# A change to a kernel

A Trainium2 kernel in raw Bass. Each change is traced through the code before it is run; then its result is given, and at the end why.

## The inputs

From the reference program:

~~~python
D_MODEL = 1024
BATCH = 1
SEQ = 1024
DEPTH = 2
N_A = DEPTH // 2
N_B = DEPTH - N_A
N_HEADS = 16
HEAD_DIM = D_MODEL // N_HEADS
CONV_WIDTH = 3
D_FF = ((8 * D_MODEL // 3 + 255) // 256) * 256
DILATED_GROUPS = ((128, 1), (512, 4), (2048, 16))
BLOCK = 128
EPS = 1e-6
kernel_name = "yoco_shortconv_dilated_alibi_trunk"
_drawn_inputs = setup_inputs
def setup_inputs(seed: int = 0) -> dict:
    key = jax.random.key(seed)
    ks = jax.random.split(key, 12)
    f32 = jnp.float32
    nrm = lambda k, shape, fan_in: jax.random.normal(k, shape, f32) * (fan_in ** -0.5)
    return {
        "x": jax.random.normal(ks[0], (BATCH, SEQ, D_MODEL), f32),
        "norm_g": 1.0 + 0.05 * jax.random.normal(ks[1], (DEPTH, 4, D_MODEL), f32),
        "conv_in_w": nrm(ks[2], (N_A, D_MODEL, 3 * D_MODEL), D_MODEL),
        "conv_w": nrm(ks[3], (N_A, CONV_WIDTH, D_MODEL), CONV_WIDTH),
        "conv_out_w": nrm(ks[4], (N_A, D_MODEL, D_MODEL), D_MODEL),
        "kv_norm_g": 1.0 + 0.05 * jax.random.normal(ks[5], (D_MODEL,), f32),
        "kv_w": nrm(ks[6], (D_MODEL, 2 * D_MODEL), D_MODEL),
        "q_w": nrm(ks[7], (N_B, D_MODEL, D_MODEL), D_MODEL),
        "o_w": nrm(ks[8], (N_B, D_MODEL, D_MODEL), D_MODEL),
        "ffn_in_w": nrm(ks[9], (DEPTH, D_MODEL, 2 * D_FF), D_MODEL),
        "ffn_out_w": nrm(ks[10], (DEPTH, D_FF, D_MODEL), D_FF),
    }
def setup_inputs(seed=0):
    import zlib
    import numpy as np
    out = dict(_drawn_inputs(seed))
    spreads = {}
    factors = {}
    for name, (base, spread) in spreads.items():
        noise = np.random.default_rng([zlib.crc32(name.encode()), seed]).standard_normal(out[name].shape)
        drawn = base * np.exp(spread * noise) if base else spread * noise
        out[name] = __import__('jax').numpy.asarray(drawn.astype(out[name].dtype))
    for name, factor in factors.items():
        out[name] = (out[name] * factor).astype(out[name].dtype)
    return out
~~~

## The kernel

This version passes the check below. Parts that the changes do not touch are left out, as marked.

~~~python
from contextlib import ExitStack
import numpy as np
import concourse.bass as bass
from concourse import mybir
F32 = mybir.dt.float32
F32R = mybir.dt.float32r
BF16 = mybir.dt.bfloat16
F16 = mybir.dt.float16
I32 = mybir.dt.int32
ALU = mybir.AluOpType
ACT = mybir.ActivationFunctionType
P = 128
HALF = 512
# ... lines 14 to 20 left out
PHASES = ("norm0", "conv_in", "conv_out", "norm1", "up0", "down0", "norm2",
          "attn", "oturn", "oproj", "norm3", "up1", "down1", "norm4")
# ... lines 23 to 25 left out
SUM_OF = {0: 0, 1: 3, 4: 1, 5: 2}
# ... lines 27 to 29 left out
DOWN_SLOTS = {"down0": (1, 2, 0), "down1": (2, 1, 0)}
CT3, CB22, CB11, CB21, CT2, CT1, CT4 = range(7)
CONV_SUM = {CT3: 0, CB22: 3, CT2: 2, CT1: 1}
CONV_RAW = {CB11: (0, 0), CB21: (0, 1), CT4: (1, 1)}
CONV_BANKS = (4, 5, 6, 7, 0, 1, 2, 3)
# ... lines 35 to 40 stand in the diff
MIXED = (M6, M5, M1, M7, M2)
class DownPlan:
    def __init__(self, pairs):
        n = self.pairs = pairs
# ... lines 45 to 53 left out
        self.at = {pm: q for q, pm in enumerate(rounds)}
# ... lines 55 to 96 left out
    def sums(self, q):
# ... lines 98 to 100 left out
        self.sem = sem
        self.start = {}
        total = CREDIT
        for ph in PHASES:
            self.start[ph] = total
            total += per_phase.get(ph, 0)
    def at(self, phase, count):
        return self.sem, count + self.start[phase]
def trunk(nc, x, norm_g, conv_in_w, conv_w, conv_out_w, kv_norm_g, kv_w, q_w, o_w,
          ffn_in_w, ffn_out_w, out):
    _, SEQ, D = x.shape
    TT = SEQ // P
# ... lines 113 to 115 left out
    HT = TT // 2
    HD = 64
# ... lines 118 to 123 left out
    QN = plan.count
# ... lines 125 to 128 left out
    for ph in PHASES:
# ... lines 130 to 132 left out
    with ExitStack() as ctx:
        sem = lambda name: ctx.enter_context(nc.semaphore(name))
        keep = lambda name, shape, dt=F32: ctx.enter_context(nc.sbuf_tensor(name, [P, *shape], dt))
# ... lines 136 to 138 left out
        square1 = keep("square1", [TT])
        square2 = keep("square2", [TT])
        mean0 = keep("mean0", [TT])
        mean1 = keep("mean1", [TT])
        mean2 = keep("mean2", [TT])
        rstd1 = keep("rstd1", [TT])
# ... lines 145 to 153 left out
        def at(kb, name, shape, dt=F32):
            return nc.alloc_sbuf_tensor_at(name, [P, *shape], dt, offset=base + int(kb * KB))
# ... lines 156 to 165 left out
        acc_tile = [at(24 + 4 * t if t < HT else 196 + 4 * (t - HT), f"acc_tile{t}", [D])
                    for t in range(TT)]
        resid = at(112, "resid", [TT, D])
# ... lines 169 to 178 left out
        xn = at(152, "xn", [2, D])
        y_lo_start = at(152, "y_lo_start", [KT // 2, SEQ], F32R)
        sums = at(152, "sums", [4, HALF])
        w_first = [at(168 + 8 * i, f"w_first{i}", [2, CHUNK], F32R) for i in range(SPLIT_RING)]
# ... lines 183 to 188 stand in the diff
        xr = at(196, "xr", [KT // 2, HALF])
        t3 = at(204, "t3", [KT // 2, HALF])
        g_pre = at(212, "g_pre", [D])
# ... lines 192 to 200 left out
        g_post = at(216, "g_post", [D])
# ... lines 202 to 232 left out
        def acc_half(t, j):
            return acc_tile[t][:, j * HALF:(j + 1) * HALF]
        psum = ctx.enter_context(nc.psum_tensor("banks", [P, 8, HALF], F32))
# ... lines 236 to 250 left out
        spilled, stored = sem("spilled"), sem("stored")
        k_stacked = [sem(f"k_stacked{e}") for e in range(2)]
        q_stacked = [sem(f"q_stacked{e}") for e in range(2)]
        def signal(name, **per_phase):
            return Signal(sem(name), per_phase)
# ... lines 256 to 268 left out
        down_done = signal("down_done", **of_down(QN))
# ... lines 270 to 289 left out
        sq1_done = signal("sq1_done", **with_post)
# ... lines 291 to 311 left out
        mix_done = signal("mix_done", conv_out=TT, oproj=TT, down0=TT, down1=TT)
# ... lines 313 to 321 left out
        up_lo = signal("up_lo", **of_products)
        u2_done = signal("u2_done", **of_sets)
        u3_done = signal("u3_done", **of_sets)
        c22_done = signal("c22_done", **of_sets)
        c21_done = signal("c21_done", **of_sets)
        c12_done = signal("c12_done", **of_sets)
        c11_done = signal("c11_done", **of_sets)
        v_sum_done = signal("v_sum_done", **of_sets)
        hid1_done = signal("hid1_done", **of_ffn)
        hid2_done = signal("hid2_done", **of_ffn)
        mix_made = signal("mix_made", up0=5 * FT // 2, up1=5 * FT // 2)
# ... lines 333 to 338 stand in the diff
        c22_sum = signal("c22_sum", **of_down(HT))
        t3_done = signal("t3_done", **of_blocks)
        t3_lo_done = signal("t3_lo_done", **of_blocks)
# ... lines 342 to 359 left out
        left_gained = signal("left_gained", **of_down(HT))
        mean0_done = signal("mean0_done", conv_out=TT, oproj=TT, **of_down(HT))
        mean1_done = signal("mean1_done", **with_post)
        x_new = signal("x_new", **with_left)
        rstd1_done = signal("rstd1_done", **with_post)
# ... lines 365 to 436 left out
                eng.wait_ge(*chunk_done.at(ph, HT * (group + 1)))
        def up_bank(k):
            return UP_BANKS[k % 8]
# ... lines 440 to 445 stand in the diff
        def token_block(m, part):
            whole = (x_hi, x_lo)[part]
            if m in (CT2, CT1, CT3):
# ... lines 449 to 467 left out
        CONV_TAKEN = {CT3: u3_done, CB22: c12_done, CB11: s1_done, CB21: c11_done, CT2: u2_done, CT1: c22_done,
                      CT4: c21_done}
# ... lines 470 to 482 left out
        LAG = {"norm0": (0, 0, 0, 2), "norm1": (1, 2, 3, 5), "norm2": (1, 2, 3, 5),
               "norm3": (1, 2, 3, 5), "norm4": (1, 0, 0, 0)}
        AFTER = {"norm1": "conv_out", "norm2": "down0", "norm3": "oproj", "norm4": "down1"}
# ... lines 486 to 495 left out
        def tile_finished(eng, ph, p, i):
            if i < HT - 1:
                eng.wait_ge(*down_tile.at(ph, (HT - 1) * plan.ends.index(p) + i + 1))
            else:
                eng.wait_ge(*down_done.at(ph, plan.last[p] + 1))
# ... lines 501 to 529 left out
        SCORE, PROB, OUT, TURN, PROJ = 0, 2, 4, 5, 6
# ... lines 531 to 541 left out
        def _(sp):
# ... lines 543 to 693 left out
            sp.wait_ge(*up_lo.at("conv_in", PRODUCTS * (CSETS - 1)))
# ... lines 695 to 700 left out
            def load_projection(pos, g):
                col = g * (2 * P) + (pos // 3) * P
                src = (kv_w, kv_w, q_w[0])[pos % 3]
# ... lines 704 to 766 left out
                load_row_block("oproj", o_w[0], c)
            stack_queries((0, PAIRS - 1), 1)
            for c in range(HT, 2 * KT):
                if c == KT:
# ... lines 771 to 782 stand in the diff
                  pv_done, o_turned)
            def weights(n, ph, moving=0):
                pe.wait_ge(*lo_ready.at(ph, moving + n))
            def half_product(w_of, out_bank, h, hook=None):
                passes = [(w, a, k) for w, a in ((0, x_hi), (0, x_lo), (1, x_hi))
                          for k in range(KT)]
                for i, (w, a, k) in enumerate(passes):
                    mm = pe.matmul(bank(out_bank), w_of[:, w, k * P:(k + 1) * P],
                                   a[:, k, h * HALF:(h + 1) * HALF],
                                   start=(i == 0), stop=(i == len(passes) - 1))
                    if i == len(passes) - 1:
                        mm.then_inc((chunk_done if h else half_done).sem, 1)
# ... lines 795 to 820 left out
            def turn_tile(ph, t, src):
# ... lines 822 to 824 left out
                for k in range(KT):
                    mm = pe.transpose(psum[:, b + k // 4, (k % 4) * P:(k % 4 + 1) * P],
                                      src[:, k, :], ident[:])
                mm.then_inc(xt_turned.sem, 1)
            def turn(ph, t):
# ... lines 830 to 835 left out
                if ph in OF_MIXER:
                    if t < HT:
                        pe.wait_ge(*mix_done.at(AFTER[ph], 2 * ((t + 1) % 2) + 2))
                    elif t < HT + 2:
                        pe.wait_ge(*mix_first.at(AFTER[ph], TT))
                    elif t == HT + 2:
                        pe.wait_ge(*mix_done.at(AFTER[ph], TT))
# ... lines 843 to 846 left out
                elif ph == "norm2" and t < 2:
                    pe.wait_ge(*c21_sum.at("down0", 2 * t + 2))
                    pe.wait_ge(*c22_part.at("down0", 2 * t + 2))
                elif ph == "norm2" and HT <= t < HT + 2:
                    pe.wait_ge(*c22_sum.at("down0", 2 * (t - HT) + 2))
                turn_tile(ph, t, xn_tile(ph, t))
            def turn_output(t):
# ... lines 854 to 861 left out
                for k in range(KT):
                    mm = pe.transpose(psum[:, b + k // 4, (k % 4) * P:(k % 4 + 1) * P],
                                      by_tile(resid[:, t, :])[:, k, :], ident[:])
                mm.then_inc(xt_turned.sem, 1)
            def turn_lead(j):
# ... lines 867 to 870 left out
                for t in range(many):
                    for k in range(2):
                        mm = pe.transpose(lead_banks(j)[:, t, k, :],
                                          by_tile(resid[:, t0 + t, :])[:, 2 * q + k, :], ident[:])
                mm.then_inc(lead_turned.sem, 1)
            token_rows = {"conv_out": (lambda k: y_hi[:, k], y_lo_rows),
                          "oproj": (lambda k: x_hi[:, k], lambda k: x_lo[:, k])}
            def tile_chunk(ph, norm_ph, c, t):
# ... lines 879 to 904 left out
                for i, (a, w, k) in enumerate(passes):
                    mm = pe.matmul(bank(token_bank(ph, half, t)), a(2 * q + k)[:, t * P:(t + 1) * P],
# ... lines 907 to 941 left out
            def conv_set_product(n, p):
# ... lines 943 to 953 left out
                for i, (a, b, q) in enumerate(passes):
                    mm = pe.matmul(bank(CONV_BANKS[k % 8]), conv_part(p, a)[:, q * P:(q + 1) * P],
# ... lines 956 to 965 left out
            def up_product(ph, norm_ph, n, p):
                pe.wait_ge(*up_lo.at(ph, PRODUCTS * n + p + 1))
                if n == 0:
                    if p == 0:
                        pe.wait_ge(*t3_lo_done.at(norm_ph, HT))
                        pe.wait_ge(*mix_done.at(AFTER[norm_ph], HT + 1))
                    elif p == 1:
                        pe.wait_ge(*xl_ready.at(norm_ph, HT))
                        pe.wait_ge(*mix_done.at(AFTER[norm_ph], HT + 2))
# ... lines 975 to 987 left out
                for i, (a, b, q) in enumerate(passes):
                    mm = pe.matmul(bank(b_out), up_part(ph, p, a)[:, q * P:(q + 1) * P],
                                   block(RIGHT_OF[p], b)[:, q, :],
                                   start=(i == 0), stop=(i == len(passes) - 1))
                mm.then_inc(up_done.sem, 1)
            def up_half(ph, norm_ph, p, h):
                pe.wait_ge(*up_lo.at(ph, p + 1))
# ... lines 995 to 1002 left out
                for i, (a, b, q) in enumerate(passes):
                    mm = pe.matmul(bank(up_bank(p))[:, cols], up_part(ph, p, a)[:, q * P:(q + 1) * P],
                                   block(RIGHT_OF[p], b)[:, q, cols],
                                   start=(i == 0), stop=(i == len(passes) - 1))
                if h:
                    mm.then_inc(up_done.sem, 1)
# ... lines 1009 to 1040 left out
            def down_layer(ph, norm_ph, turning):
# ... lines 1042 to 1058 left out
                def tile_product(q, i):
# ... lines 1060 to 1063 left out
                        bank_free(q, i)
                    side = down_part(ph, q)
                    passes = ((0, 0), (0, 1), (1, 0))
                    for j, (a, b) in enumerate(passes):
# ... lines 1068 to 1089 stand in the diff
            def project(r, i):
                moving, fixed = r
                pos, i = i // PER_HALF, i % PER_HALF
                part, h = ORDER[pos]
                c = 3 * fixed + part
                if i == 0:
                    if h == 0:
                        pe.wait_ge(*lo_ready.at("attn", moving * 3 + (c + 1)))
                    done = moving * 2 + 2 * fixed
                    if pos == 0:
                        pe.wait_ge(*q_lo_done.at("attn", done - 1))
                    elif pos == 1:
                        pe.wait_ge(*q_lo_done.at("attn", done))
                    elif pos in (2, 4):
                        pe.wait_ge(*k_lo_done.at("attn", done + pos // 2))
                    else:
                        pe.wait_ge(*vv_lo.at("attn", done + pos // 2))
                n, k = i // KT, i % KT
                w, a = ((0, x_hi), (0, x_lo), (1, x_hi))[n]
                mm = pe.matmul(bank(PROJ + pos % 2), w_split(chunk0["attn"] + c)[:, w, k * P:(k + 1) * P],
                               a[:, k, h * HALF:(h + 1) * HALF],
                               start=(i == 0), stop=(i == PER_HALF - 1))
                if i == PER_HALF - 1:
                    mm.then_inc((chunk_done if h else half_done).sem, 1)
            def turn_values(r, h, b=PROJ + 1):
# ... lines 1115 to 1118 left out
                for j in range(4):
                    mm = pe.transpose(psum[:, b, j * P:(j + 1) * P],
                                      att["v_t"][:, j * P:(j + 1) * P], ident[:])
                mm.then_inc(v_turned.sem, 1)
            def attend(a, s0, s1, filled, last=False):
                moving, fixed = a
                steps = moving * STEPS + fixed * STEPS
                def scores(s):
# ... lines 1127 to 1130 left out
                    if i % 4 == 0:
                        halves = moving * 2 + (2 * pair + 1 + i // 4)
                        pe.wait_ge(q_stacked[e], halves * 32)
# ... lines 1134 to 1136 left out
                    for lo in range(0, n_keys, HALF):
                        hi = min(lo + HALF, n_keys)
                        for n in range(2):
                            mm = pe.matmul(psum[:, b + lo // HALF, 0:hi - lo],
# ... lines 1141 to 1143 left out
                    mm.then_inc(s_done.sem, 1)
                def turn_probs(s):
# ... lines 1146 to 1151 left out
                    for j in range(i + 1):
                        mm = pe.transpose(psum[:, b + j // 4, (j % 4) * P:(j % 4 + 1) * P],
                                          att["scores"][:, s % 2, j * P:(j + 1) * P], ident[:])
                    mm.then_inc(p_turned.sem, 1)
                def outputs(s):
# ... lines 1157 to 1161 left out
                    for j in range(i + 1):
                        mm = pe.matmul(psum[:, OUT, 0:2 * P].rearrange("p (n q) -> p n q", n=2),
# ... lines 1164 to 1166 left out
                    mm.then_inc(pv_done.sem, 1)
# ... lines 1168 to 1219 left out
            def project_first(pos, i):
# ... lines 1221 to 1235 left out
                mm = pe.matmul(bank(PROJ + pos % 2),
# ... lines 1237 to 1239 left out
                if i == PER_HALF - 1:
                    mm.then_inc((chunk_done if h else half_done).sem, 1)
# ... lines 1242 to 1250 left out
            for n in range(2):
                mm = pe.matmul(psum[:, SCORE, 0:P], att["q_stack"][:, 0, 0:P],
                               att["k_stack"][:, 0, n, 0:P], start=(n == 0), stop=(n == 1))
            mm.then_inc(s_done.sem, 1)
# ... lines 1255 to 1265 left out
        def _(act):
# ... lines 1267 to 1271 left out
            def prepare(n, moving=0):
# ... lines 1273 to 1284 left out
                elif n == chunk0["attn"] + 1:
                    act.wait_ge(*down_done.at("down0", QN - 2))
                elif n == chunk0["attn"] + 2:
                    act.wait_ge(*down_done.at("down0", QN))
# ... lines 1289 to 1316 left out
            def x_again(t):
                act.dma_start(resid[:, t, :], x_spill[t]).then_inc(x_in[t], 16)
            def first_square(ph, t):
                token_finished(act, ph, 0, t)
                square(bank(token_bank(ph, 0, t)), square0[:, t:t + 1], sq0_done, ph)
# ... lines 1322 to 1336 left out
            def sums_high(ph, t, i):
                m, src = ((T1_X, in_rows(xr, t)), (T2_X, in_rows(t3, t)), (T4_X, t4_tile[:]))[i]
                act.wait_ge(*chunk_done.at(AFTER[ph], 2 * KT))
# ... lines 1340 to 1350 stand in the diff
                if p in RAW_OF:
                    part, inner = RAW_OF[p]
                    act.wait_ge(up_in[n % 2], 32 * (layer * (FT // 2) + n // 2 + 1))
                    src = raw_up[n % 2][:, part, inner * HALF:(inner + 1) * HALF]
                else:
                    act.wait_ge(*summed.at(ph, 4 * n + SUM_OF[p] + 1))
                    src = weight_sum(SUM_OF[p])
# ... lines 1358 to 1371 left out
                act.copy(up_part(ph, p, 0), src).then_inc(up_hi.sem, 1)
# ... lines 1373 to 1381 left out
            def output_square(ph, t):
                token_finished(act, AFTER[ph], 1, t)
                square(bank(token_bank(AFTER[ph], 1, t)), square1[:, t:t + 1], sq1_done, ph)
                last_square.append(sq1_done.at(ph, t + 1))
# ... lines 1386 to 1490 left out
            def left_scaled(ph, t):
                m = left(mixed(ph, t))
                act.wait_ge(*mix_done.at(AFTER[ph], t + 1))
                act.wait_ge(*rstd1_done.at(ph, t + 1))
                act.activation(m, m, ACT.Copy, scale=rstd1[:, t:t + 1]).then_inc(mix_scaled.sem, 1)
            def second_square(ph, t):
                if ph == "norm0":
                    act.wait_ge(x_in[t], 16)
                else:
                    if t < with_left.get(ph, 0):
                        act.wait_ge(*x_new.at(ph, t + 1))
# ... lines 1502 to 1578 left out
            conv_in()
            act.dma_start(g_post[:], row(norm_g[0, 1])).then_inc(post_in, 16)
            token_product("conv_out", "norm1", 0)
            def split_high(ph, q):
# ... lines 1583 to 1589 stand in the diff
                    act.wait_ge(*dve_sum.at(ph, plan.sums(q)))
                act.copy(down_part(ph, q)[:, 0], down_raw[q % len(DOWN_AT)][:]) \
                    .then_inc(down_hi.sem, 2)
            def up_layer(ph, norm_ph, down):
                act.wait_ge(*x_new_right.at(norm_ph, TT))
                act.dma_start(g_post[:], row(norm_g[0 if ph == "up0" else 1, 3])) \
                    .then_inc(post_in, 16)
                def third_gated(n):
                    act.wait_ge(*c21_done.at(ph, n + 1))
                    act.activation(third_gate[:], third_gate[:], ACT.Silu).then_inc(silu1_done.sem, 1)
                for k in range(PRODUCTS * FT):
# ... lines 1601 to 1616 left out
                    elif p == 6:
                        act.wait_ge(*c22_done.at(ph, n + 1))
# ... lines 1619 to 1621 left out
            def down_layer(ph, norm_ph):
                pre = norm_ph == "norm2"
                def take_m3(i):
                    tile_finished(act, ph, M3, i)
                    act.copy(acc_half(HT + i, 1), bank(down_bank(False, i))).then_inc(m3_taken.sem, 1)
                def take_m5(i):
                    tile_finished(act, ph, M5, i)
                    act.activation(acc_half(i, 0), bank(down_bank(True, i)), ACT.Copy, scale=-1.0) \
                        .then_inc(m5_taken.sem, 1)
                def take_m1(i):
# ... lines 1632 to 1634 left out
                    act.copy(acc_half(i, 0), bank(down_bank(False, i))).then_inc(m1_taken.sem, 1)
                def first_square(t):
                    act.wait_ge(*c11_sum.at(ph, t + 1))
                    act.wait_ge(*c12_sum.at(ph, t + 1))
                    square(acc_tile[t][:], square1[:, t:t + 1], sq1_done, norm_ph)
                    last_square.append(sq1_done.at(norm_ph, t + 1))
                def left_square(i):
                    act.wait_ge(*c21_sum.at(ph, i + 1))
                    square(acc_half(HT + i, 0), square0[:, HT + i:HT + i + 1], sq0_done, ph)
# ... lines 1644 to 1650 stand in the diff
                    act.activation(acc_tile[t][:], resid[:, t, :], ACT.Copy, scale=rstd2[:, t:t + 1]) \
                        .then_inc(xn_first.sem, 1)
                for q in range(DOWN_RING, QN):
                    split_high(ph, q)
                    for t in range(HT):
# ... lines 1656 to 1665 left out
                        if pre and q == 63 + t:
                            second_square(norm_ph, t)
                        if pre and q == 66 + t:
# ... lines 1669 to 1671 left out
                        if pre and q == (72, 73, 74, 75)[t]:
                            high_part(norm_ph, t)
                    if pre and q == 73:
                        prepare(chunk0["attn"])
                if pre:
                    prepare(chunk0["attn"] + 1)
                for i in range(HT + 2):
                    if i < HT:
                        right_square(i)
                    if pre and i == HT + 1:
                        high_part(norm_ph, HT)
                    if pre and 0 <= i - 2 < HT:
                        second_square(norm_ph, HT + i - 2)
                if pre:
                    for t in range(HT + 1, TT - 1):
                        high_part(norm_ph, t)
            up_layer("up0", "norm1", "down0")
            down_layer("down0", "norm2")
            act.dma_start(x_spill.rearrange("t p d -> p t d"), resid[:]).then_inc(spilled, 16)
            def project(r, pos, order=ORDER):
# ... lines 1692 to 1706 left out
                else:
# ... lines 1708 to 1710 left out
                    act.activation(att["q_parts"][:, 0], bank(b), ACT.Copy,
                                   scale=-float(HD) ** -0.5).then_inc(q_hi_done.sem, 1)
# ... lines 1713 to 1718 left out
            def attend(a, s0, s1, filled, last=False):
# ... lines 1720 to 1741 left out
                if last:
                    project((0, fixed), 5)
                    for s in range(STEPS):
# ... lines 1745 to 1751 left out
                        if s == HT + 1:
                            act.dma_start(g_post[:, HALF:], row(norm_g[1, 1, HALF:])).then_inc(post_in, 16)
# ... lines 1754 to 1766 left out
                    act.dma_start(g_post[:, 0:HALF], row(norm_g[1, 1, 0:HALF])).then_inc(post_in, 16)
# ... lines 1768 to 1786 left out
            def exponentials(steps, s, last=False):
# ... lines 1788 to 1790 left out
                act.activation(att["scores"][:, s % 2, 0:n], att["scores"][:, s % 2, 0:n],
                               ACT.Exp, bias=neg_max[:, s % 2:s % 2 + 1], scale=-1.0,
                               accum_out=den[:, s % 2:s % 2 + 1]).then_inc(exp_done.sem, 1)
# ... lines 1794 to 1812 left out
            attend((0, PAIRS - 1), 0, STEPS, 0, True)
            token_product("oproj", "norm3", KT - 2)
            up_layer("up1", "norm3", "down1")
            down_layer("down1", "norm4")
# ... lines 1817 to 1823 stand in the diff
                  lead_lo, k_lo_done, q_lo_done, vv_lo, max_done, pl_done, sum_done,
                  rden_done, o_done, t_sum_done, t_lo_done, conv_summed)
            f32 = lambda a: a.bitcast(F32)
            def prepare(n, moving=0):
# ... lines 1828 to 1878 left out
            def sums_low(ph, t, i):
                m, src = ((T1_X, in_rows(xr, t)), (T2_X, in_rows(t3, t)), (T4_X, t4_tile[:]))[i]
# ... lines 1881 to 1891 left out
            def take_output(ph, half, t):
                norm_ph = {"conv_out": "norm1", "oproj": "norm3"}[ph]
                if half:
                    dve.wait_ge(*sq1_done.at(norm_ph, t + 1))
# ... lines 1896 to 1899 left out
                dve.tensor_tensor(dst, by_tile(bank(token_bank(ph, half, t))),
                                  by_tile(g_post[:, cols * HALF:(cols + 1) * HALF]),
                                  ALU.mult).then_inc((mix_done if half else mix_first).sem, 1)
            def right_added(ph, t):
                dve.wait_ge(*mix_done.at(AFTER[ph], t + 1))
                dve.wait_ge(*rstd1_done.at(ph, t + 1))
                x_tile = right(by_tile(resid[:, t, :]))
                dve.scalar_tensor_tensor(out=x_tile, in0=right(mixed(ph, t)),
                                         scalar=rstd1[:, t:t + 1], in1=x_tile,
                                         op0=ALU.mult, op1=ALU.add).then_inc(x_new_right.sem, 1)
            def whole_added(ph, t):
                dve.wait_ge(*mix_done.at(AFTER[ph], t + 1))
                if ph in OF_MIXER:
                    dve.wait_ge(*mix_first.at(AFTER[ph], t + 1))
                dve.wait_ge(*rstd1_done.at(ph, t + 1))
                if ph in OF_MIXER:
                    dve.wait_ge(x_in[t], 32 if ph == "norm1" else 48)
                dve.scalar_tensor_tensor(out=by_tile(resid[:, t, :]), in0=mixed(ph, t),
                                         scalar=rstd1[:, t:t + 1], in1=by_tile(resid[:, t, :]),
                                         op0=ALU.mult, op1=ALU.add).then_inc(x_new_right.sem, 1)
# ... lines 1920 to 1931 left out
            def up_low(ph, k):
                n, p = divmod(k, PRODUCTS)
                if p in RAW_OF:
                    part, inner = RAW_OF[p]
                    src = raw_up[n % 2][:, part, inner * HALF:(inner + 1) * HALF]
                else:
                    src = weight_sum(SUM_OF[p])
# ... lines 1939 to 2300 left out
            def up_layer(ph, down):
# ... lines 2302 to 2316 left out
                for k in range(PRODUCTS * FT):
# ... lines 2318 to 2336 left out
                    elif p == 5:
# ... lines 2338 to 2340 left out
                        dve.tensor_tensor(second_up[:], first_up[:], product_of(5), ALU.add) \
                           .then_inc(u2_done.sem, 1)
                        dve.wait_ge(*u2_done.at(ph, n + 1))
                        dve.wait_ge(*hid1_done.at(ph, n))
                        dve.tensor_tensor(third_gate[:], second_up[:], product_of(0), ALU.add) \
                           .then_inc(u3_done.sem, 1)
# ... lines 2347 to 2349 left out
                        dve.tensor_tensor(second_up[:], second_up[:], product_of(1), ALU.add) \
                           .then_inc(c12_done.sem, 1)
                        dve.wait_ge(*u3_done.at(ph, n + 1))
                        dve.tensor_tensor(gate2[:], third_gate[:], product_of(4), ALU.add) \
                           .then_inc(c22_done.sem, 1)
                    elif p == 6:
                        dve.wait_ge(*u2_done.at(ph, n + 1))
                        if n < FT - 1:
                            dve.tensor_tensor(first_up[:], first_up[:], product_of(3), ALU.add) \
                               .then_inc(c11_done.sem, 1)
                        dve.wait_ge(*up_done.at(ph, k + 1))
                        dve.wait_ge(*c22_done.at(ph, n + 1))
                        dve.tensor_tensor(third_gate[:], third_gate[:], product_of(6), ALU.add) \
                           .then_inc(c21_done.sem, 1)
                        if n == FT - 1:
                            dve.tensor_tensor(first_up[:], first_up[:], product_of(3), ALU.add) \
                               .then_inc(c11_done.sem, 1)
# ... lines 2367 to 2371 left out
            def down_layer(ph, norm_ph):
                pre = norm_ph == "norm2"
# ... lines 2374 to 2379 left out
                def sum_c11(i):
                    tile_finished(dve, ph, M7, i)
                    dve.wait_ge(*m1_taken.at(ph, i + 1))
                    dve.tensor_tensor(acc_half(i, 0), bank(down_bank(True, i)), acc_half(i, 0), ALU.add) \
                       .then_inc(c11_sum.sem, 1)
                def add_m2(i):
                    tile_finished(dve, ph, M2, i)
                    dve.wait_ge(*m4_added.at(ph, i + 1))
                    dve.tensor_tensor(acc_half(HT + i, 0), bank(down_bank(True, i)), acc_half(HT + i, 0), ALU.add) \
# ... lines 2389 to 2391 left out
                    dve.tensor_tensor(acc_half(HT + i, 1), acc_half(HT + i, 1), bank(down_bank(True, i)), ALU.subtract) \
                       .then_inc(c22_part.sem, 1)
                def sum_c22(i):
                    tile_finished(dve, ph, M6, i)
                    dve.wait_ge(*c22_part.at(ph, i + 1))
                    dve.tensor_tensor(acc_half(HT + i, 1), bank(down_bank(False, i)), acc_half(HT + i, 1), ALU.add) \
                       .then_inc(c22_sum.sem, 1)
                def gain_first(t):
                    dve.wait_ge(*sq1_done.at(norm_ph, t + 1))
                    dve.tensor_tensor(acc_tile[t][:], acc_tile[t][:], g_post[:], ALU.mult) \
                       .then_inc(mix_done.sem, 1)
                def gain_right(i):
                    dve.wait_ge(*sq1_done.at(norm_ph, HT + i + 1))
                    dve.wait_ge(*left_gained.at(ph, i + 1))
                    dve.tensor_tensor(acc_half(HT + i, 1), acc_half(HT + i, 1), g_post[:, HALF:], ALU.mult) \
                       .then_inc(mix_done.sem, 1)
                for q in range(DOWN_RING, QN):
# ... lines 2409 to 2412 left out
                    for t in range(HT):
# ... lines 2414 to 2421 left out
                        if q == 62 + t:
                            right_added(norm_ph, t)
                        if pre and q == (73, 74, 75, 76)[t]:
# ... lines 2425 to 2430 stand in the diff
                        sum_c22(i + 1)
                    if i < HT:
                        gain_right(i)
                    if 0 <= i - 1 < HT:
                        whole_added(norm_ph, HT + i - 1)
                    if pre and i == 1:
                        prepare(chunk0["attn"] + 1)
                    if pre and i >= 2 and i - 2 < HT - 2:
                        normed(norm_ph, HT + i - 2)
                if pre:
# ... lines 2441 to 2445 left out
            up_layer("up0", "down0")
            down_layer("down0", "norm2")
# ... lines 2448 to 2454 left out
            def window_counts(n):
                window, dilation = DILATED_GROUPS[n]
                this = rest if n else count
                if dilation == 1:
                    table(dve.tensor_scalar(this, dist, float(window), None, ALU.is_le))
                else:
# ... lines 2461 to 2463 left out
                    if window < SEQ:
                        table(dve.scalar_tensor_tensor(out=this, in0=dist, scalar=float(window),
                                                       in1=this, op0=ALU.is_le, op1=ALU.mult))
# ... lines 2467 to 2523 left out
            def negated_scores(steps, s, last=False):
# ... lines 2525 to 2528 left out
                dve.tensor_tensor_reduce(
# ... lines 2530 to 2532 left out
                    accum_out=neg_max[:, s % 2:s % 2 + 1]).then_inc(max_done.sem, 1)
# ... lines 2534 to 2645 left out
        def _(pool):
# ... lines 2647 to 2741 left out
            def left_added(ph, t):
                pool.wait_ge(*mix_scaled.at(ph, t + 1))
                x_tile = left(by_tile(resid[:, t, :]))
                pool.tensor_tensor(x_tile, x_tile, left(mixed(ph, t)), ALU.add).then_inc(x_new.sem, 1)
            def sums_low(ph, t, i):
                m, src = ((T1_X, in_rows(xr, t)), (T2_X, in_rows(t3, t)), (T4_X, t4_tile[:]))[i]
                pool.wait_ge(*tc_hi_done.at(ph, HIGHED[ph].index((t, i)) + 1))
                pool.tensor_tensor(in_block(m, 1, t), src, in_block(m, 0, t).bitcast(F32),
                                   ALU.subtract).then_inc(tc_lo_done.sem, 1)
            def down_layer(ph, norm_ph):
                pre = norm_ph == "norm2"
                def sum_c12(i):
                    pool.wait_ge(*m3_taken.at(ph, i + 1))
                    pool.wait_ge(*m5_taken.at(ph, i + 1))
                    pool.tensor_tensor(acc_half(i, 1), acc_half(HT + i, 1), acc_half(i, 0), ALU.add) \
                        .then_inc(c12_sum.sem, 1)
                def gain_left(i):
                    t = HT + i
                    pool.wait_ge(*sq0_done.at(ph, i + 1))
                    pool.tensor_scalar(mean0[:, t:t + 1], square0[:, t:t + 1], 1.0 / D, EPS,
                                       ALU.mult, ALU.add).then_inc(mean0_done.sem, 1)
                    pool.tensor_tensor(acc_half(t, 0), acc_half(t, 0), g_post[:, 0:HALF], ALU.mult) \
                        .then_inc(left_gained.sem, 1)
                def whole_root(i):
                    t = HT + i
                    pool.wait_ge(*sq1_done.at(norm_ph, t + 1))
                    pool.wait_ge(*mean0_done.at(ph, i + 1))
                    pool.tensor_scalar(mean1[:, t:t + 1], square1[:, t:t + 1], 1.0 / D,
                                       mean0[:, t:t + 1], ALU.mult, ALU.add).then_inc(mean1_done.sem, 1)
                    root(mean1, rstd1, t, mean1_done, rstd1_done, norm_ph)
                pool.wait_ge(post_in, 16 * (2 if pre else 5))
                for q in range(QN):
                    for t in range(HT):
                        if q == 25:
                            sum_c12(t)
                        if q == 60 + t:
                            inverse_root(square1, mean1, rstd1, t, sq1_done, mean1_done, rstd1_done,
# ... lines 2779 to 2781 left out
                        if pre and q == 65 + t:
                            inverse_root(square2, mean2, rstd2, t, sq2_done, mean2_done, rstd2_done,
                                         norm_ph)
                    if pre and q == 8:
                        build_gains()
                    if pre and q in (72, 73):
# ... lines 2788 to 2797 stand in the diff
                layer = 0 if ph == "up0" else 1
                a11, a12 = (raw_up[n % 2][:, 0, i * HALF:(i + 1) * HALF] for i in range(2))
                a21, a22 = (raw_up[n % 2][:, 1, i * HALF:(i + 1) * HALF] for i in range(2))
# ... lines 2801 to 2803 left out
                for i, (out_, a, b, op) in enumerate((
# ... lines 2805 to 2808 left out
                    if n:
                        pool.wait_ge(*up_lo.at(ph, PRODUCTS * (n - 1) + (1, 5, 6, 2)[i]))
# ... lines 2811 to 2816 left out
            def conv_t3_sum():
# ... lines 2818 to 2821 left out
                done = 0
                for k in range(KT // 2):
                    for out_, a, b, op in ((t_sum(CT3), *parts[0], ALU.subtract),
# ... lines 2825 to 2827 left out
                        done += 1
                        pool.wait_ge(*t3_sum_done.at("conv_in", done))
# ... lines 2830 to 2856 left out
            pool.wait_ge(*down_lo.at("down0", 2 * QN))
# ... lines 2858 to 2889 left out
~~~

## The check

Each version is built for the chip and then run in the instruction-level simulator with its race detector on. The run must end, and the outputs must be finite and agree with the reference within bounds. A version can fail by a data race, a semaphore race, a deadlock, NaN or inf, wrong values, a read of memory that it has not written, or a refusal by the build. The simulator fills memory that was never written with NaN and refuses most reads of bytes that still belong to an earlier tile.

## Change 1, to the kernel above

~~~diff
--- before.py
+++ after.py
@@ -35,6 +35,7 @@
 CONV_PLAIN = 6
 M3, M5, M1, M4, M7, M2, M6 = range(7)
 DOWN_RING = 3
+BY_TILE = {"down0": 2, "down1": 6}
 DOWN_AT = (144, 148, 152, 156, 8, 12, 16, 20, 40, 44)
 SECOND_AT = (194, 212, 214, 160, 162, 164, 166)
 SECOND_LAST = 3
@@ -183,6 +184,8 @@
         w_second = [at((168, 176, 0)[i], f"w_second{i}", [2, CHUNK], F32R) for i in range(SPLIT_RING)]
         w_third = [at(kb, f"w_third{i}", [2, CHUNK], F32R) for i, kb in enumerate((152, 8))]
         down_split = at(168, "down_split", [DOWN_RING, 2, 2, HALF], F32R)
+        down_last = at(48, "down_last", [BY_TILE["down1"], 2, 2, HALF], F32R)
+        last_gained = at(8, "last_gained", [HALF])
         up_split = at(168, "up_split", [PRODUCTS, 2, HALF], F32R)
         junk = at(192, "junk", [D], BF16)
         t4_tile = at(194, "t4_tile", [KT // 2, P])
@@ -333,6 +336,7 @@
         down_lo = signal("down_lo", **of_down(2 * QN))
         dve_sum = signal("dve_sum", **of_down(plan.sums(QN - 1)))
         m4_added = signal("m4_added", **of_down(HT))
+        end_done = signal("end_done", norm4=2 * HT)
         c11_sum = signal("c11_sum", **of_down(HT))
         c21_sum = signal("c21_sum", **of_down(HT))
         c22_part = signal("c22_part", **of_down(HT))
@@ -440,6 +444,8 @@
         def up_part(ph, p, part):
             return up_split[:, UP_SLOTS[ph][p], part, :]
         def down_part(ph, q):
+            if ph == "down1" and q >= QN - BY_TILE[ph]:
+                return down_last[:, q - (QN - BY_TILE[ph])]
             return down_split[:, DOWN_SLOTS[ph][q % DOWN_RING]]
         def weight_sum(i):
             return sums[:, i, :]
@@ -771,12 +777,16 @@
                     load_set("up1", 1, 0)
                 load_row_block("oproj", o_w[0], c)
             load_ffn(1)
-            for t in range(TT):
-                if t < HT:
-                    sp.wait_ge(*x_new.at("norm4", t + 1))
+            for t in range(HT):
+                sp.wait_ge(*x_new.at("norm4", t + 1))
                 sp.wait_ge(*x_new_right.at("norm4", t + 1))
                 sp.dma_start(out[0, t * P:(t + 1) * P, :], resid[:, t, :]).then_inc(stored, 16)
-            sp.wait_ge(stored, 16 * TT)
+            for t in range(HT, TT):
+                for j in range(2):
+                    sp.wait_ge(*end_done.at("norm4", 2 * (t - HT) + j + 1))
+                    sp.dma_start(out[0, t * P:(t + 1) * P, j * HALF:(j + 1) * HALF],
+                                 resid[:, t, j * HALF:(j + 1) * HALF]).then_inc(stored, 16)
+            sp.wait_ge(stored, 16 * (TT + HT))
         @program.tensor
         def _(pe):
             grant(pe, lead_turned, half_done, chunk_done, tok_done, down_done, down_tile, up_done, xt_turned, v_turned, s_done, p_turned,
@@ -1068,22 +1078,23 @@
                         mm = pe.matmul(bank(b_out), side[:, a, 0, i * P:(i + 1) * P], side[:, b, 1, :],
                                        start=(p in (M3, M5, M1, M2) and first and j == 0),
                                        stop=(last and j == len(passes) - 1), skip_group_check=True)
-                    if i == HT - 1 and q < QN - 2:
+                    if i == HT - 1 and q < QN - BY_TILE[ph]:
                         mm.then_inc(down_done.sem, 1)
                     elif i == HT - 1 and q == QN - 1:
-                        mm.then_inc(down_done.sem, 2)
+                        mm.then_inc(down_done.sem, BY_TILE[ph])
                     elif i < HT - 1 and last:
                         mm.then_inc(down_tile.sem, 1)
-                for q in range(QN - 2):
+                for q in range(QN - BY_TILE[ph]):
                     pe.wait_ge(*down_lo.at(ph, 2 * (q + 1)))
                     for i in range(HT):
                         tile_product(q, i)
                     for t in range(HT):
                         if turning and q == (69, 70, 72, 73)[t]:
                             turn(norm_ph, t)
-                pe.wait_ge(*down_lo.at(ph, 2 * QN))
                 for i in range(HT):
-                    for q in range(QN - 2, QN):
+                    for q in range(QN - BY_TILE[ph], QN):
+                        if i == 0:
+                            pe.wait_ge(*down_lo.at(ph, 2 * (q + 1)))
                         tile_product(q, i)
             up_layer("up0", "norm1")
             down_layer("down0", "norm2", True)
@@ -1340,11 +1351,11 @@
                 act.wait_ge(*tc_done.at(ph, summed_at(ph, t, i)))
                 act.copy(in_block(m, 0, t), src).then_inc(tc_hi_done.sem, 1)
             last_square = []
-            def square(src, sums, done, ph):
+            def square(src, sums, done, ph, scale=1.0):
                 if last_square:
                     act.wait_ge(*last_square[-1])
                 junk_out = junk[:, 0:src.shape[-1]] if len(src.shape) == 2 else by_tile(junk[:])
-                act.activation(junk_out, src, ACT.Square, accum_out=sums).then_inc(done.sem, 1)
+                act.activation(junk_out, src, ACT.Square, scale=scale, accum_out=sums).then_inc(done.sem, 1)
             def up_high(ph, k):
                 n, p = divmod(k, PRODUCTS)
                 layer = 0 if ph == "up0" else 1
@@ -1583,7 +1594,7 @@
                 up = ph.replace("down", "up")
                 if q < DOWN_RING:
                     act.wait_ge(*up_done.at(up, PRODUCTS * (FT - 1) + 2 * (q + 1)))
-                else:
+                elif q < QN - BY_TILE[ph] or ph == "down0":
                     act.wait_ge(*down_done.at(ph, q - DOWN_RING + 1))
                 down_landed(act, ph, q)
                 if plan.makes(q):
@@ -1644,7 +1655,8 @@
                     last_square.append(sq0_done.at(ph, i + 1))
                 def right_square(i):
                     act.wait_ge(*c22_sum.at(ph, i + 1))
-                    square(acc_half(HT + i, 1), square1[:, HT + i:HT + i + 1], sq1_done, norm_ph)
+                    square(acc_half(HT + i, 1), square1[:, HT + i:HT + i + 1], sq1_done, norm_ph,
+                           1.0 if pre else float(D) ** -0.5)
                     last_square.append(sq1_done.at(norm_ph, HT + i + 1))
                 def normed_first(t):
                     act.wait_ge(*rstd2_done.at(norm_ph, t + 1))
@@ -1817,7 +1829,7 @@
         @program.vector
         def _(dve):
             grant(dve, lo_ready, u_done, tap_done, ymul_done, yl_done, mix_first, mix_done, x_new_right,
-                  up_lo, u2_done, u3_done, c22_done, c21_done, c12_done, c11_done,
+                  up_lo, u2_done, u3_done, c22_done, c21_done, c12_done, c11_done, end_done,
                   v_sum_done, hid1_done, hid2_done, mix_made,
                   down_lo, dve_sum, m4_added, c11_sum, c21_sum, c22_part, c22_sum, t3_done, t3_lo_done, tc_done, tc_lo_dve, xn_ready,
                   xl_ready, table_step, bias_ready, slope_ready,
@@ -2425,6 +2437,27 @@
                             low_part(norm_ph, t)
                     if pre and q == 74:
                         prepare(chunk0["attn"])
+                def end_added(i, halves):
+                    t = HT + i
+                    dve.wait_ge(*rstd1_done.at(norm_ph, t + 1))
+                    dve.wait_ge(*mix_done.at(ph, t + 1))
+                    for j in halves:
+                        part = resid[:, t, j * HALF:(j + 1) * HALF]
+                        gained = last_gained[:] if j and i == HT - 1 else acc_half(t, j)
+                        dve.scalar_tensor_tensor(out=part, in0=gained, scalar=rstd1[:, t:t + 1], in1=part,
+                                                 op0=ALU.mult, op1=ALU.add).then_inc(end_done.sem, 1)
+                if not pre:
+                    for i in range(HT):
+                        sum_c22(i)
+                        if i == HT - 1:
+                            dve.wait_ge(*left_gained.at(ph, i + 1))
+                            dve.wait_ge(*c22_sum.at(ph, i + 1))
+                            dve.tensor_tensor(last_gained[:], acc_half(HT + i, 1), g_post[:, HALF:], ALU.mult) \
+                               .then_inc(mix_done.sem, 1)
+                        else:
+                            gain_right(i)
+                        end_added(i, (0, 1))
+                    return
                 sum_c22(0)
                 for i in range(HT + 2):
                     if i + 1 < HT:
@@ -2788,10 +2821,20 @@
                         scale_chunk(q - 72)
                 for i in range(HT):
                     gain_left(i)
+                def end_root(i):
+                    t = HT + i
+                    pool.wait_ge(*sq1_done.at(norm_ph, t + 1))
+                    pool.wait_ge(*mean0_done.at(ph, i + 1))
+                    pool.tensor_scalar(rstd1[:, t:t + 1], square1[:, t:t + 1], mean0[:, t:t + 1], -0.5,
+                                       ALU.add, ALU.pow).then_inc(rstd1_done.sem, 1)
+                if not pre:
+                    for i in range(HT):
+                        end_root(i)
+                    return
                 for i in range(HT + 2):
                     if i < HT:
                         whole_root(i)
-                    if pre and i >= 2:
+                    if i >= 2:
                         inverse_root(square2, mean2, rstd2, HT + i - 2, sq2_done, mean2_done,
                                      rstd2_done, norm_ph)
             def weight_sums(ph, n, which=(0, 1, 2, 3)):
~~~

### Trace

1. Hunks in order.
   - `BY_TILE` gives 2 rounds for down0 and 6 for down1.
   - `down_last` sits at 48, with 8 KiB per round (2*2*512*4), so 48 to 96. `last_gained` sits at 8 and takes 2 KiB.
   - A new signal `end_done` counts 2*HT = 8.
   - `down_part` sends the last six down1 rounds to `down_last`.
   - SP stores tiles 4..7 by halves.
   - PE runs the last six rounds tile by tile, and the final increment is 6.
   - `square` gains `scale`, and `split_high` drops a wait.
   - `right_square` scales by D^-0.5 for norm4, and `grant` adds `end_done`.
   - DVE gets a new tail, `end_added`. Pool gets a new tail, `end_root`.

2. Round count. D_FF is (2730+255)//256*256 = 2816. Seven products over 11 slices of 256 would give 77 rounds; `plan.count` is left out, but the schedule constants run to 76, which fits. QN = 77 is used below, so down1's tail is q = 71..76.

3. Do the `down_done` counts still reach every wait? For down1, q = 0..70 each give 1, making 71, and q = 76 at i = 3 gives 6, making 77. A value of 72..76 is reached only at the end. `split_high` at q = 70 waits for 68, and q = 71..76 now skip the wait, which would otherwise have asked for 69..74 and could have stalled. For down0, q = 76 waits for 74, and q = 73 supplies that. The `prepare` waits for QN-2 and QN are on down0, where `BY_TILE` is 2 as before. These counts agree.

4. Do the `down_tile` counts get scrambled? `tile_finished` waits for `(HT - 1) * plan.ends.index(p) + i + 1`, which assumes that products end one after another. If two products ended inside 71..76, tile-major order would mix their increments. The plan's rounds are left out. PE itself bounds them: in down0 `turn` after q = 69 and q = 70 waits for `c21_sum` and `c22_part` at 2 and 4, which need M2's tiles, the fourth through `down_done.at(ph, plan.last[p] + 1)`. In the passing code PE would block itself if M2 ended after q = 70. M7 feeds `c11_sum`, and the first squares follow it; DVE's `right_added` at 62 needs them. So only M6 ends in the tail, and its tiles 0, 1 and 2 raise the count to 19, 20 and 21 in order. Closed by those waits.

5. PE tail. With i = 0, PE waits for `down_lo` at 144, 146, ..., 154 before rounds 71..76. Tiles 1..3 reuse all six splits, which is safe because each has its own slot (0..5, at 48, 56, ..., 88). ACT and DVE produce these without needing any tail matmul, since the ACT wait is gone and M2's tiles are complete by q = 70. No cycle is visible. Tile i finishes before tile i+1 starts; DVE reads `bank(down_bank(False, i))` while PE writes another tile's bank, so no PSUM bank is shared at that moment.

6. Who else holds 48 to 96 when ACT first writes `down_last` at q = 71? Printed neighbours are `acc_tile` at 24..40 and 196..212, raw slots at 40..48, `resid` at 112..144 and `down_split` at 168..192. The allocations of `x_hi` and `x_lo` are left out; two 32 KiB tiles plausibly fill this gap. The last readers of these bytes would be the up1 matmuls. ACT at q = 3 waited for `down_done` 1, an increment PE gives after all of up1; the Trainium skill's TensorE page says that matmuls complete in program order. So those reads precede. The norm4 code shown builds no new x blocks. Nothing printed conflicts, though the hidden allocations cannot be checked.

7. Does `down_last`'s low half have an order? The DVE lines for it are left out; they go through `down_part`, as ACT's `down_part(ph, q)[:, 0]` does, so the name follows the new address. PE's wait on `down_lo` covers it.

8. `last_gained` at 8..10 lies under raw slot `DOWN_AT[4]` = 8. Slot 4 serves q = 74 (74 % 10 = 4), inside the tail. Is its data still being read? The write waits for `c22_sum` 4; `sum_c22(3)` waited for `down_done` 77, which followed PE's waits for `down_lo` up to 154. The split of round 74 was therefore done reading. No q = 84 refills the slot. This closes.

9. DVE tail, i = 0. `sum_c22(0)` raises `c22_sum` to 1; ACT's `right_square(0)` follows and raises `sq1_done` to 5; Pool's `end_root(0)` raises `rstd1_done` to 5. DVE in `gain_right(0)` waits for `sq1_done` 5 and `left_gained` 1 and raises `mix_done` to 5. `end_added` waits for `rstd1_done` 5 and `mix_done` 5, then writes two halves and raises `end_done` to 1 and 2. A middle trip, i = 2, has t = 6 and counts of 7. None of these waits depends on a later DVE instruction.

10. Last trip, i = 3. DVE multiplies `acc_half(7, 1)` into `last_gained` while ACT may still square the same bytes; both only read, and the product goes elsewhere, so there is no overwrite. `mix_done` becomes 8. `end_added` waits for it before reading `last_gained`, which supplies the same-engine wait that the Trainium skill's VectorE page requires. `acc_half(7, 0)` was gained by Pool, with `left_gained` 4 waited for. `g_post` is loaded: Pool's `post_in` wait precedes its `left_gained` increments.

11. Values. `square` gives the sum of (x*D^-0.5)^2 for the right half, that is sum/D. `mean0` is square0/D + EPS. `end_root` forms (square1 + mean0)^-0.5, the wanted reciprocal root. Only columns 4..7 of norm4 are scaled, and `whole_root`, which would divide by D again, is skipped by the `return`. Pool's operands are SBUF columns, one pointer scalar and one immediate. The Trainium skill does not say whether `pow` is allowed there; the body of `root` is left out. `ALU.pow` is a two-operand ALU op in the same `tensor_scalar` form, and no printed rule refuses it.

12. Layout of the result. `whole_added` wrote `by_tile(resid)` from `mixed`; the new code pairs `resid[:, t, j*HALF:...]` with `acc_half(t, j)`, and gains use the same half of `g_post`. Columns match.

13. Counts that lose increments: `x_new_right` and `mean1_done` reach only 4 in norm4. SP's waits on `x_new_right` now stop at t = 3, and norm4 is the last phase, so no later start is shifted. `mean1_done` for tiles 4..7 was used by `whole_root` alone, now skipped.

14. Stores. SP waits for `end_done` 1..8, issues 4 + 8 = 12 DMAs, and waits for 192 = 16*(8+4). `end_done` is in DVE's `grant`, as its `CREDIT` start requires. Halves do not overlap.

15. Weighing. No certain fault was found. The riskiest new access is the write of `down_last` over 48 to 96 without a per-round `down_done` wait; the private slots and the earlier `act.wait_ge(*down_done.at(ph, q - DOWN_RING + 1))` close it as far as the lines show. The remaining doubts are the hidden allocations and `pow` on Pool. The forecast is that this version passes.

Verdict before the run: it passes the check (chance of passing: 82 in 100).

### Result

The version was refused by the build.

~~~text
AssertionError: tensor_scalar on nc.gpsimd: op0=add and op1=pow must each be one of bypass, add, subtract, mult, max, min, is_equal, is_gt, is_ge, is_le, is_lt, the Pool engine's TENSOR_SCALAR op set (neuron-cc: NCC_IXCG966 "Instruction engine check failed (Pool)"; a bit-vector op pair is a Vector-engine-only form there, NCC_IBIR766). not_equal and the bit-vector ops run on nc.vector.tensor_scalar; divide, pow, mod and abs_max on neither engine's tensor_scalar
  line 2678, in trunk: @program.gpsimd
  line 2914, in _: down_layer("down1", "norm4")
  line 2832, in down_layer: end_root(i)
  line 2828, in end_root: pool.tensor_scalar(rstd1[:, t:t + 1], square1[:, t:t + 1], mean0[:, t:t + 1], -0.5,
~~~

## Trying a fix

The build refuses `end_root`'s `pool.tensor_scalar`: op0=add is in the Pool set that the message lists, op1=pow is not, and the message says that pow runs on neither engine's `tensor_scalar`. Change 1 added that instruction; `down_layer("down1", "norm4")` reaches it through `end_root(i)`. Step 11 doubted `pow` but let it pass. Moving the line to DVE would be refused too. A repair has to supply (square1 + mean0)^-0.5 and the `rstd1_done` increment by legal operations. `whole_root` shows how: form `mean1`, raise `mean1_done`, call `root`. Since `right_square` already scales by D^-0.5, `mean1` needs only square1 + mean0, with no second division by D. `end_root` is the one printed place that uses `ALU.pow`.

~~~diff
--- before.py
+++ after.py
@@ -2826,6 +2826,7 @@
                     pool.wait_ge(*sq1_done.at(norm_ph, t + 1))
                     pool.wait_ge(*mean0_done.at(ph, i + 1))
-                    pool.tensor_scalar(rstd1[:, t:t + 1], square1[:, t:t + 1], mean0[:, t:t + 1], -0.5,
-                                       ALU.add, ALU.pow).then_inc(rstd1_done.sem, 1)
+                    pool.tensor_tensor(mean1[:, t:t + 1], square1[:, t:t + 1], mean0[:, t:t + 1], ALU.add) \
+                        .then_inc(mean1_done.sem, 1)
+                    root(mean1, rstd1, t, mean1_done, rstd1_done, norm_ph)
                 if not pre:
                     for i in range(HT):
~~~

Pool adds two columns with `tensor_tensor`, a form it already uses, and calls `root` with the arguments that the kernel before the change used for norm4. `mean1_done` again climbs from 4 to 8, and `rstd1_done` should follow. The refusal stopped the build, so a second fault may still show: the left-out allocations under `down_last` at 48 to 96, or the order of the last six rounds. Those doubts are moderate, and a pass remains likelier. Chance of passing: 80 in 100.

The patched version passed the check.

The run confirms that the refusal is gone and that no second fault showed under the check; the patched version was not run on a chip. The patch cures the fault: `pow` is replaced by a legal sum and the `root` call, not hidden. It gives up the folding of the root into one Pool instruction, and keeps the scaled square, the private slots and the tile-by-tile tail. The body of `root` is left out, so how it forms the power stays unseen.

## Why change 1 failed

The deciding rule comes from the build's message: both ops of a Pool `tensor_scalar` must be in the Pool engine's op set. Before the change, `whole_root` kept to it by stopping its own `tensor_scalar` at `ALU.mult, ALU.add` and leaving the power to `root`. For down0 that path still serves, because `pre` is true for norm2.

On a chip. The build refuses this version, so no program exists and nothing reaches a chip.

The trace in hindsight. Step 11 went wrong. It reached the right line and then closed with "`ALU.pow` is a two-operand ALU op in the same `tensor_scalar` form, and no printed rule refuses it." That took the absence of a rule for legality. The printed code gave a warning: `whole_root` passes `mean1` to a separate `root(...)`, whose body is not printed, while the change folds that root into one Pool op that no other printed Pool line uses. Step 15 kept `pow` only as a remaining doubt and ranked `down_last` above it.

Two smaller points: step 4's counts 19, 20 and 21 assume that M6 is seventh in `plan.ends`, which is not printed, and step 6 rested partly on "plausibly". The patched version keeps `down_last`, `last_gained` and the reordered tail, so the run found no fault there.

To carry over. When a change adds or alters a Pool `tensor_scalar`, check each of its ALU ops against the set that engine accepts; `pow` is refused there, and by the message on the Vector engine's `tensor_scalar` as well.
